# A change to a kernel

A Trainium2 kernel in Tile for eight cores. Each change is traced through the code before it is run; then its result is given, and at the end why.

## The inputs

From the reference program:

~~~python
D_MODEL = 1024
BATCH = 1
SEQ = 256
DEPTH = 2
D_MIX = D_MODEL
N_MIXERS = 4
D_GROUP = D_MIX // N_MIXERS
HEADS_PER_MIXER = 4
HEAD_DIM = D_GROUP // HEADS_PER_MIXER
POOL_WINDOWS = (2, 4, 8, 16)
CONV_WIDTH = 3
CHUNK = 128
D_FF = 2816
D_IN = D_GROUP * 7
SPLITS = tuple(D_GROUP * i for i in (1, 2, 3, 4, 5, 6))
ALPHA = (2 * DEPTH) ** 0.25
BETA = (8 * DEPTH) ** -0.25
LN_EPS = 1e-5
kernel_name = "hybrid_headgroup_fourier_pool_conv_gmlp_encoder"
_drawn_inputs = setup_float32
def setup_float32(seed: int = 0) -> dict:
    key = jax.random.key(0)
    ks = jax.random.split(key, 24)
    L = DEPTH
    def nrm(k, shape, scale):
        return jax.random.normal(k, shape, jnp.float32) * scale
    return {
        "x": nrm(ks[0], (BATCH, SEQ, D_MODEL), 1.0),
        "ffn1_w_gate": nrm(ks[1], (L, D_MODEL, D_FF), D_MODEL ** -0.5),
        "ffn1_w_up": nrm(ks[2], (L, D_MODEL, D_FF), D_MODEL ** -0.5),
        "ffn1_w_down": nrm(ks[3], (L, D_FF, D_MODEL), BETA * D_FF ** -0.5),
        "ln1_g": 1.0 + nrm(ks[4], (L, D_MODEL), 0.05),
        "ln1_b": nrm(ks[5], (L, D_MODEL), 0.02),
        "mix_w_in": nrm(ks[6], (L, D_MODEL, D_IN), D_MODEL ** -0.5),
        "pool_w": nrm(ks[7], (L, HEADS_PER_MIXER, HEAD_DIM, HEAD_DIM), HEAD_DIM ** -0.5),
        "pool_scale": 1.0 + nrm(ks[8], (L, D_GROUP), 0.1),
        "conv_w": nrm(ks[9], (L, CONV_WIDTH, D_GROUP), CONV_WIDTH ** -0.5),
        "gmlp_ln_g": 1.0 + nrm(ks[10], (L, D_GROUP), 0.05),
        "gmlp_ln_b": nrm(ks[11], (L, D_GROUP), 0.02),
        "gmlp_w_s": nrm(ks[12], (L, HEADS_PER_MIXER, CHUNK, CHUNK), CHUNK ** -0.5),
        "gmlp_b_s": 1.0 + nrm(ks[13], (L, HEADS_PER_MIXER, CHUNK), 0.02),
        "mix_w_out": nrm(ks[14], (L, D_MIX, D_MODEL), BETA * D_MIX ** -0.5),
        "ln2_g": 1.0 + nrm(ks[15], (L, D_MODEL), 0.05),
        "ln2_b": nrm(ks[16], (L, D_MODEL), 0.02),
        "ffn2_w_gate": nrm(ks[17], (L, D_MODEL, D_FF), D_MODEL ** -0.5),
        "ffn2_w_up": nrm(ks[18], (L, D_MODEL, D_FF), D_MODEL ** -0.5),
        "ffn2_w_down": nrm(ks[19], (L, D_FF, D_MODEL), BETA * D_FF ** -0.5),
        "ln3_g": 1.0 + nrm(ks[20], (L, D_MODEL), 0.05),
        "ln3_b": nrm(ks[21], (L, D_MODEL), 0.02),
    }
def setup_float32(seed=0):
    import zlib
    import numpy as np
    out = dict(_drawn_inputs(seed))
    spreads = {}
    factors = {'pool_scale': 10.966, 'gmlp_ln_g': 17.499, 'gmlp_ln_b': 43.366, 'gmlp_b_s': 22.001}
    for name, (base, spread) in spreads.items():
        noise = np.random.default_rng([zlib.crc32(name.encode()), seed]).standard_normal(out[name].shape)
        drawn = base * np.exp(spread * noise) if base else spread * noise
        out[name] = __import__('jax').numpy.asarray(drawn.astype(out[name].dtype))
    for name, factor in factors.items():
        out[name] = (out[name] * factor).astype(out[name].dtype)
    return out
def setup_inputs():
    return {k: jnp.asarray(v).astype(jnp.bfloat16) for k, v in setup_float32(0).items()}
~~~

## The kernel

This version passes the check below. Parts that the changes do not touch are left out, as marked.

~~~python
import numpy as np
import ml_dtypes
from concourse import mybir
import concourse.bass as bass
BF = mybir.dt.bfloat16
F32 = mybir.dt.float32
AF = mybir.ActivationFunctionType
ALU = mybir.AluOpType
ENG = mybir.EngineType
DEPTH = 2
D = 1024
FF = 352
FT = ((0, 128), (128, 128), (256, 96))
ALPHA = (2 * DEPTH) ** 0.25
EPS = 1e-5
GROUP = [list(range(8))]
NB = 6
YSPLIT = {(0, 1): 64, (1, 0): 64, (3, 1): 64, (4, 0): 64, (5, 1): 64}
ZSPLIT = {(1, 0): 64, (4, 0): 64}
def input_shard_spec():
    ax = ("core_a", "core_b", "hbm")
    return {
        "ffn1_w_gate": (None, None, ax),
        "ffn1_w_up": (None, None, ax),
        "ffn1_w_down": (None, ax, None),
        "ffn2_w_gate": (None, None, ax),
        "ffn2_w_up": (None, None, ax),
        "ffn2_w_down": (None, ax, None),
    }
# ... lines 30 to 54 left out
def kernel(tc, ins, outs):
    nc = tc.nc
    V, A, G, PE, SP = nc.vector, nc.scalar, nc.gpsimd, nc.tensor, nc.sync
# ... lines 58 to 71 left out
    LNS = ("ln1", "ln2", "ln3")
    with tc.sbuf_pool(name="w", bufs=1) as wp, tc.sbuf_pool(name="xb", bufs=1) as xp, \
            tc.sbuf_pool(name="tmp", bufs=2) as tp, tc.psum_pool(name="ps", bufs=1) as pp:
        def T(shape, dt, name):
            return wp.tile(shape, dt, name=name)
        def psum(shape, dt, tag, bufs, name):
            return pp.tile(shape, dt, tag=tag, bufs=bufs, name=name)
        def gu_bank(shape, name, dt=F32):
            return psum(shape, dt, "gu", 3, name)
        def misc_bank(shape, name, dt=F32):
            return psum(shape, dt, "misc", 3, name)
        state = {"anchor": None}
        def load(dst, src):
            ins_ = SP.dma_start(out=dst, in_=src)
            if state["anchor"] is not None:
                tc.add_manual_dep(
                    ins_.ins, state["anchor"].ins.name,
                    mybir.DependencyInfo(mybir.DependencyClass.Sync, mybir.DependencyReason.DATA), reason="pace")
            return ins_
        identb = T([128, 128], BF, "identb")
# ... lines 92 to 99 left out
        wd = [T([128, 3, D], BF, f"wd{i}") for i in range(4)]
        def ffn_loads(i):
            l, nm = i // 2, ("ffn1", "ffn2")[i % 2]
            g = ins[nm + "_w_gate"][l].rearrange("(k p) f -> p k f", p=128)
            u = ins[nm + "_w_up"][l].rearrange("(k p) f -> p k f", p=128)
            dn = ins[nm + "_w_down"][l]
            r = []
            for k in range(0, 8, 2):
                r.append(lambda k=k: load(wg[i][:, k:k + 2, :], g[:, k:k + 2, :]))
                r.append(lambda k=k: load(wu[i][:, k:k + 2, :], u[:, k:k + 2, :]))
            r.append(lambda: load(wd[i][:, 0, :], dn[0:128, :]))
            r.append(lambda: load(wd[i][:, 1, :], dn[128:256, :]))
            r.append(lambda: load(wd[i][0:96, 2, :], dn[256:352, :]))
            return r
        wap = [T([128, 8, 128], BF, f"wap{l}") for l in range(DEPTH)]
# ... lines 115 to 132 left out
        def mix_loads(l):
            wi = ins["mix_w_in"][l].rearrange("(k p) c -> p k c", p=128)
            wo_d = ins["mix_w_out"][l].rearrange("(m r) d -> m r d", m=4)
            r = []
            r.append(lambda: load(wap[l][:, :, 0:64], wi[:, :, bass.ds(grp * 64, 64)]))
            r.append(lambda: load(wap[l][:, :, 64:128], wi[:, :, bass.ds(grp * 64 + 256, 64)]))
            for q in range(4):
                r.append(lambda q=q: load(wt[l][:, :, 32 * q:32 * q + 32], wi[:, :, bass.ds(pid * 32 + 256 * (q + 2), 32)]))
            for k in range(0, 8, 4):
                r.append(lambda k=k: load(wn[l][:, k:k + 4, 96:352], wi[:, k:k + 4, 1536:1792]))
            for p, m in enumerate((2, 0, 1, 3)):
                r.append(lambda p=p, m=m: load(wo[l][32 * p:32 * p + 32, :],
                                               wo_d[m:m + 1, bass.ds(pid * 32, 32), :].rearrange("o r d -> (o r) d")))
            return r
# ... lines 147 to 178 left out
        small.append((pw[64:128, :, :], ins["pool_w"][:, bass.ds(ggrp, 1), :, bass.ds(gpar * 32, 32)].rearrange("l o c j -> (o c) l j")))
        small.append((psc[64:128, :, :], ins["pool_scale"][None, :, bass.ds(gpid * 32, 32)].to_broadcast([64, DEPTH, 32])))
        for dst, src in small:
            G.dma_start(out=dst, in_=src)
        V.memset(selx[:], 0.0)
        for t in wnf:
            V.memset(t[:, 8 * 352:], 0.0)
        for t in (*wgf, *wuf):
            V.memset(t[:, 8 * FF:8 * FF + 32], 0.0)
        for t in (fold[1], *convd, *qall, *vn, zc, cctm):
            G.memset(t[:], 0.0)
        ml0, ml1 = mix_loads(0), mix_loads(1)
        big = ffn_loads(0) + ml0[:7]
        for i, f in enumerate(big):
            f()
        late = []
        late.append((wsr[:], ins["gmlp_w_s"][:, bass.ds(grp, 1), :, :].rearrange("l o q k -> (o q) l k")))
        late.append((cw[32:64, :, :], ins["conv_w"][:, :, bass.ds(pid * 32, 32)].rearrange("l k c -> c l k")))
        late.append((bse[0:1, :, :], ins["gmlp_b_s"][:, bass.ds(grp, 1), :].rearrange("l o q -> o l q")))
        late.append((gmg[:], ins["gmlp_ln_g"][None, :, bass.ds(pid * 32, 32)].to_broadcast([128, DEPTH, 32])))
        late.append((gmb[:], ins["gmlp_ln_b"][None, :, bass.ds(pid * 32, 32)].to_broadcast([128, DEPTH, 32])))
        queue = [ml0[7]] + [lambda d=d: load(*d) for d in late]
        queue += [lambda: load(dseq[:], dft_seq[:, :].rearrange("(t p) c -> p t c", p=128)),
                 lambda: load(band[:], bands[bass.ds(grp, 1), :, :].rearrange("o (t p) c -> p (o t) c", p=128))]
        queue += ml0[8:] + ffn_loads(1)
        f2 = ffn_loads(2)
        queue += f2 + ml1 + ffn_loads(3)
        def pace(anchor, n):
            state["anchor"] = anchor
            for _ in range(n):
                if queue:
                    queue.pop(0)()
        corrg = [T([128, 2, 384], BF, f"corrg{i}") for i in range(2)]
        corrm = T([128, 512], BF, "corrm")
        lnown = T([128, 12], F32, "lnown")
        def bufs(shape, dt, nm):
            return [[xp.tile(shape, dt, name=f"{nm}{b}{h}") for h in range(2)] for b in range(NB)]
        def two(shape, dt, nm):
            t = [[xp.tile(shape, dt, name=f"{nm}{b}{h}") for h in range(2)] for b in range(2)]
            return [t[b % 2] for b in range(NB)]
        def cut(t, n):
            return [(t[:, 8 * c:8 * c + 8 * n].rearrange("p (r f) -> p r f", r=8), c, n) for c in range(0, 128, n)]
        ysend, yrecv = two([128, 8 * 128], BF, "ys"), bufs([128, 8 * 128], BF, "yr")
        zsend = two([128, 128], BF, "zs")
        zbuf = bufs([128, 8 * 128], BF, "zr")
        ypieces = {(b, h): (cut(ysend[b][h], YSPLIT.get((b, h), 128)), cut(yrecv[b][h], YSPLIT.get((b, h), 128)))
                   for b in range(NB) for h in range(2)}
        zpieces = {(b, h): cut(zbuf[b][h], ZSPLIT.get((b, h), 128)) for b in range(NB) for h in range(2)}
        zrecv = [[zbuf[b][h][:].rearrange("p (r f) -> p r f", r=8) for h in range(2)] for b in range(NB)]
        ssend, srecv = two([128, 2], F32, "ss"), bufs([128, 8, 2], F32, "sr")
        ends = [(0, 0, 128), (1, 0, 64), (1, 64, 64)]
        osend = [xp.tile([n, 128], BF, name=f"os{i}") for i, (h, c, n) in enumerate(ends)]
        orecv = [xp.tile([n, 8, 128], BF, name=f"or{i}") for i, (h, c, n) in enumerate(ends)]
        esend = [xp.tile([n, 2], F32, name=f"es{i}") for i, (h, c, n) in enumerate(ends)]
        erecv = [xp.tile([n, 8, 2], F32, name=f"er{i}") for i, (h, c, n) in enumerate(ends)]
        shared = [t[:] for g_ in (yrecv, zbuf[:NB - 1], srecv[:NB - 1], [orecv, erecv]) for r in g_ for t in r]
        xt0 = xp.tile([128, 8, 256], BF, name="xt0")
        xres = [[xp.tile([128, 128], BF, name=f"xres{p}{h}") for h in range(2)] for p in range(2)]
        rows = [[xp.tile([128, 128], BF, name=f"rows{p}{h}") for h in range(2)] for p in range(2)]
        rbc = [[xp.tile([128, 128], BF, name=f"rbc{p}{h}") for h in range(2)] for p in range(2)]
        rs = [xp.tile([128, 1], F32, name=f"rs{h}") for h in range(2)]
        rsb = [xp.tile([128, 1], BF, name=f"rsb{h}") for h in range(2)]
        epsv = [xp.tile([128, 1], F32, name=f"epsv{h}") for h in range(2)]
        with tc.collective(replica_groups=GROUP, shared_outs=shared, sems=45) as cc, \
                tc.manual_schedule(engines={ENG.PE, ENG.DVE, ENG.Activation, ENG.Pool}):
            sem_i = [0]
            def exchange(dst, src, **kw):
                s = cc.sems[sem_i[0]]
                sem_i[0] += 1
                inc = cc.remote_dma_broadcast_einops(dst, src, remote_sem=s, **kw)
                cc.wait_inc(s, inc, acquire=[dst])
            def all_gather(dst, src):
                exchange(dst, src, repeat="R p f -> S p R f")
            def all_to_all(dst, src):
                exchange(dst, src, rearrange="R p S f -> S p R f")
            def warm_up(n):
                w = misc_bank([128, 512], "wps")
                for i in range(n):
                    PE.matmul(w[:], warm[:, 0:128], warm[:], start=True, stop=True)
            def initial():
                for h in range(2):
                    for kk in range(0, 8, 4):
                        t = misc_bank([128, 4, 128], "tps", BF)
                        for k in range(4):
                            PE.transpose(t[:, k, :], xn[:, h, (kk + k) * 128:(kk + k + 1) * 128], identb[:])
                        if kk:
                            A.activation(xt0[:, kk:kk + 4, 128 * h:128 * h + 128], t[:], AF.Copy)
                        else:
                            V.tensor_copy(xt0[:, kk:kk + 4, 128 * h:128 * h + 128], t[:])
            def prep_own():
                for h in range(2):
                    V.tensor_copy(xres[1][h][:].rearrange("p (o t) -> p o t", o=1), xt0[:, bass.ds(vpid, 1), 128 * h:128 * h + 128])
                o = misc_bank([128, 12], "ops")
                PE.matmul(o[:], lnr[:], ownsel[:], start=True, stop=True)
                V.tensor_copy(lnown[:], o[:])
            def prep_ln():
                t = gu_bank([128, 96], "tps", BF)
                PE.transpose(t[:], lnr[:], identb[0:96, 0:96])
                tv = t[:].rearrange("p (j q l k) -> p j l q k", j=3, q=2, l=DEPTH)
                for l in range(DEPTH):
                    V.tensor_copy(gbx[:, 3 * l:3 * l + 3, :, :], tv[:, :, l])
                V.tensor_copy(selx[:, 0:5, 2:4], ownsel[:, 0:10].rearrange("p (a q) -> p a q", q=2))
                for q in range(2):
                    V.tensor_copy(own_bc[:, q, :], ownsel[:, 10 + q:11 + q].to_broadcast([96, 128]))
            def prep_corrx():
                for a0, n in ((0, 4), (4, 2)):
                    t = psum([128, 4, 128], F32, "y", 2, "cps")
                    for a in range(n):
                        PE.matmul(t[:, a, :], selx[:, a0 + a, :], lnr[:], start=True, stop=True)
                    A.activation(corrx[:, a0:a0 + n, :], t[:, 0:n, :], AF.Copy)
            def prep_mix_small(l):
                if l:
                    G.tensor_copy(fold[l][0:64, 0:64], fold[0][0:64, 0:64])
                G.tensor_tensor(fold[l][64:128, 64:96], pw[64:128, l, :], psc[64:128, l, :], ALU.mult)
            def prep_mix_conv(l):
                cwf = tp.tile([64, 3], F32, name="cwf")
                G.tensor_copy(cwf[32:64, :], cw[32:64, l, :])
                for k in range(3):
                    G.tensor_scalar(convd[l][32:64, k, 0:32], identb[32:64, 32:64], cwf[32:64, k:k + 1], None, ALU.mult)
            class Fold:
                def __init__(self, l, bank):
                    self.l, self.bank = l, bank
                def t(self, kk):
                    t = self.bank([128, 4, 128], "tps", dt=BF)
                    for k in range(4):
                        PE.transpose(t[:, k, :], wap[self.l][:, kk + k, :], identb[:])
                    self.w = tp.tile([128, 4, 128], BF, name="wapt")
                    A.activation(self.w[:], t[:], AF.Copy)
                def m(self, kk):
                    f = self.bank([128, 4, 96], "fps")
                    for k in range(4):
                        PE.matmul(f[:, k, :], self.w[:, k, :], fold[self.l][:], start=True, stop=True)
                    if self.l == 0 and kk:
                        V.tensor_copy(wn[self.l][:, kk:kk + 4, 0:96], f[:])
                    else:
                        A.activation(wn[self.l][:, kk:kk + 4, 0:96], f[:], AF.Copy)
            def prep_mix_ws(l):
                t = psum([128, 128], BF, "y" if l else "misc", 2 if l else 3, "tps")
                PE.transpose(t[:], wsr[:, l, :], identb[:])
                A.activation(wst[l][:], t[:], AF.Copy)
            def y_bank(shape, name):
                return psum(shape, F32, "y", 2, name)
            def down_send(b, h, lhs, rhs, nk, scale, order, banks, mid=None, pre=None):
                src, dst = ypieces[b, h]
                ys = [[banks[2 * i + q]([128, 4, n], "yps") for q in range(2)] for i, (_, c, n) in enumerate(src)]
                first = None
                for k, i in order:
                    if mid is not None and k == nk - 1:
                        mid()
                        mid = None
                    _, c, n = src[i]
                    for q in range(2):
                        for d in range(4):
                            m = PE.matmul(ys[i][q][:, d, :], lhs(k, 4 * q + d), rhs(k)[:, c:c + n], start=(k == 0 and d == 0), stop=(k == nk - 1 and d == 3))
                            first = first or m
                if pre is not None:
                    pre()
                for i, (v, c, n) in enumerate(src):
                    V.tensor_scalar(v[:, 0:4, :], ys[i][0][:], scale, None, ALU.mult)
                    A.activation(v[:, 4:8, :], ys[i][1][:], AF.Copy, scale=scale)
                    all_to_all(dst[i][0], v)
                return first
            class Red:
                def __init__(self, b, h, j, l, corr_prev, end=None):
                    self.b, self.h, self.j, self.l, self.cp, self.end = b, h, j, l, corr_prev, end
                    self.c, self.n = (0, 128) if end is None else ends[end][1:]
                    self.pairs = {}
                def pair(self):
                    for v, c, n in ypieces[self.b, self.h][1]:
                        t = tp.tile([128, 4, n], BF, name=f"pair{n}")
                        V.tensor_tensor(t[:], v[:, 0:4, :], v[:, 4:8, :], ALU.add)
                        self.pairs[c] = t
                def sums(self, send=True, moments=True):
                    b, h, p = self.b, self.h, (self.b + 1) % 2
                    self.z, first = [], None
                    for _, c0, n0 in (zpieces[b, h] if self.end is None else [(None, self.c, self.n)]):
                        z = misc_bank([128, n0], "zps")
                        m = PE.matmul(z[:], identb[:], xres[p][h][:, c0:c0 + n0], start=True, stop=False)
                        first = first or m
                        if self.cp is not None:
                            PE.matmul(z[:], corrx[:, self.cp, :], rows[p][h][:, c0:c0 + n0], start=False, stop=False)
                        ys = [(v, c, n) for v, c, n in ypieces[b, h][1] if c0 <= c < c0 + n0]
                        for v, c, n in ys:
                            v, m = (self.pairs[c], 4) if c in self.pairs else (v, 8)
                            for r in range(m):
                                PE.matmul(z[:, c - c0:c - c0 + n], identb[:], v[:, r, :], start=False, stop=(r == m - 1 and c + n == c0 + n0))
                        self.z.append((z, c0, n0))
                        if self.end is None:
                            A.activation(zsend[b][h][:, c0:c0 + n0], z[:], AF.Copy, scale=lnown[:, self.col():self.col() + 1])
                    self.zb = tp.tile([128, 2, 128], BF, name="zb")
                    if send:
                        self.send()
                    if moments:
                        self.moments()
                    return first
                def col(self):
                    return 4 * self.j + 2 * self.l
                def moments(self):
                    for z, c, n in self.z:
                        A.activation(self.zb[:, 0, c:c + n], z[:], AF.Copy)
                        A.activation(self.zb[:, 1, c:c + n], z[:], AF.Square)
                        if self.end is not None:
                            A.activation(zsend[self.b][self.h][:, c:c + n], z[:], AF.Copy, scale=lnown[:, self.col():self.col() + 1])
                def send(self):
                    b, h = self.b, self.h
                    if self.end is None:
                        for v, c, n in zpieces[b, h]:
                            all_gather(v, zsend[b][h][:, c:c + n])
                def stats(self):
                    b, h, c, n = self.b, self.h, self.c, self.n
                    snd, rcv = (ssend[b][h], srecv[b][h]) if self.end is None else (esend[self.end], erecv[self.end])
                    s = misc_bank([n, 2], "sps")
                    for i in range(2):
                        PE.matmul(s[:, i:i + 1], self.zb[:, i, c:c + n], ones_b[:], start=True, stop=True)
                    V.tensor_copy(snd[:], s[:])
                    all_gather(rcv[:], snd[:])
            def chain_steps(b, h):
                st = tp.tile([128, 2], F32, name="st")
                V.tensor_reduce(st[:], srecv[b][h][:].rearrange("p r s -> p s r"), mybir.AxisListType.X, ALU.add)
                yield
                msq = tp.tile([128, 1], F32, name="msq")
                V.scalar_tensor_tensor(msq[:], st[:, 0:1], st[:, 0:1], epsln[:], ALU.mult, ALU.subtract)
                yield
                var = tp.tile([128, 1], F32, name="var")
                V.tensor_tensor(var[:], st[:, 1:2], msq[:], ALU.subtract)
                G.tensor_tensor(rs[h][:], var[:], mhalf[:], ALU.pow)
                yield
                V.tensor_scalar(lm[h][:, 0:1], st[:, 0:1], -1.0, None, ALU.mult)
                V.tensor_scalar(epsv[h][:], var[:], EPS, None, ALU.mult)
                yield
                V.tensor_tensor(lm[h][:, 1:2], var[:], rs[h][:], ALU.mult)
                V.scalar_tensor_tensor(lm[h][:, 2:3], st[:, 0:1], -1.0, rs[h][:], ALU.mult, ALU.mult)
                V.tensor_copy(rsb[h][:], rs[h][:])
            def run(*gens):
                gens = list(gens)
                while gens:
                    gens = [g for g in gens if next(g, gens) is not gens]
            def chain(b, h):
                run(chain_steps(b, h))
            def chain_bc(b, h):
                p = b % 2
                t = misc_bank([128, 128], "bps")
                first = PE.matmul(t[:], lm[h][:], identb[:], start=True, stop=True)
                A.activation(rows[p][h][:], t[:], AF.Copy)
                t = misc_bank([128, 128], "bps")
                PE.matmul(t[:], rsb[h][:].to_broadcast([128, 128]), identb[:], start=True, stop=True)
                V.tensor_copy(rbc[p][h][:], t[:])
                return first
            def residual(b, h):
                p = b % 2
                V.tensor_tensor(xres[p][h][:], zsend[b][h][:], rbc[p][h][:], ALU.mult)
            class Ffn:
                def __init__(self, b, i):
                    self.b, self.i, self.g, self.ht, self.e = b, i, {}, {}, {}
                def mm(self, h, t, j, ps=None):
                    f0, fn = FT[t]
                    zs = zpieces[self.b - 1, h]
                    ps = range(len(zs)) if ps is None else ps
                    if (h, t) not in self.g:
                        self.g[h, t] = gu_bank([128, 2, 128], "gps")
                    g, w = self.g[h, t], (wgf, wuf)[j][self.i]
                    first = None
                    for i in ps:
                        z, c, n = zs[i]
                        for k in range(8):
                            m = PE.matmul(g[:, j, c:c + n], w[:, k * FF + f0:k * FF + f0 + 128], z[:, k, :], start=(i == 0 and j == 0 and k == 0), stop=False)
                            first = first or m
                    return first
                def gu(self, h, t, ps=None):
                    m = self.mm(h, t, 0, ps)
                    self.mm(h, t, 1, ps)
                    return m
                def corr_mm(self, t, bank=misc_bank):
                    f0 = FT[t][0]
                    c = bank([128, 2, 2], "gbps")
                    first = None
                    for j, w in enumerate((wgf, wuf)):
                        for k in range(8):
                            m = PE.matmul(c[:, j, :], w[self.i][:, k * FF + f0:k * FF + f0 + 128], gbx[:, self.b - 1, :, k], start=(j == 0 and k == 0), stop=(j == 1 and k == 7))
                            first = first or m
                    V.tensor_copy(cct[t][:, :, 0:2], c[:])
                    return first
                def corr_t(self, t0, n):
                    c = psum([128, 2, 2, 128], F32, "y", 2, "cps")
                    for t in range(n):
                        for j in range(2):
                            PE.matmul(c[:, j, t, :], cct[t0 + t][:, j, :], identb[:], start=(t == 0 and j == 0), stop=(t == n - 1 and j == 1))
                    A.activation(corrg[self.b % 2][:, :, 128 * t0:128 * (t0 + n)].rearrange("p j (t c) -> p j t c", c=128), c[:, :, 0:n, :], AF.Copy)
                def prep_corr(self):
                    for t in range(3):
                        self.corr_mm(t)
                    self.corr_t(0, 2)
                    self.corr_t(2, 1)
                def corr(self, h, t):
                    f0, fn = FT[t]
                    p = (self.b - 1) % 2
                    for j in range(2):
                        PE.matmul(self.g[h, t][:, j, :], corrg[self.b % 2][:, j, 128 * t:128 * t + 128], rows[p][h][:], start=False, stop=(j == 1))
                def ep(self, h, t):
                    f0, fn = FT[t]
                    p = (self.b - 1) % 2
                    if h not in self.ht:
                        self.ht[h] = tp.tile([128, 3, 128], BF, name="ht")
                    g = self.g.pop((h, t))
                    tg = tp.tile([128, 128], BF, name=f"tg{t}")
                    tu = tp.tile([128, 128], BF, name=f"tu{t}")
                    sg = tp.tile([128, 128], BF, name=f"sg{t}")
                    V.tensor_tensor(tg[0:fn, :], g[0:fn, 0, :], rbc[p][h][0:fn, :], ALU.mult)
                    A.activation(sg[0:fn, :], tg[0:fn, :], AF.Silu)
                    V.tensor_tensor(tu[0:fn, :], g[0:fn, 1, :], rbc[p][h][0:fn, :], ALU.mult)
                    self.e[t] = (tu, sg)
                def ht_(self, h, t):
                    fn = FT[t][1]
                    tu, sg = self.e.pop(t)
                    V.tensor_tensor(self.ht[h][0:fn, t, :], tu[0:fn, :], sg[0:fn, :], ALU.mult)
                def first_gu(self, h, ks):
                    i = self.i
                    if ks[0] == 0:
                        self.g[h] = [(misc_bank if h else gu_bank)([128, 2, 128], "gps0") for _ in range(3)]
                    for t, (f0, fn) in enumerate(FT):
                        for j in range(2):
                            for k in ks:
                                PE.matmul(self.g[h][t][0:fn, j, :], wg[i][:, k, f0:f0 + fn] if j == 0 else wu[i][:, k, f0:f0 + fn],
                                          xt0[:, k, 128 * h:128 * h + 128], start=(k == 0 and j == 0), stop=(k == 7 and j == 1))
                def first_ep(self, h):
                    ht = tp.tile([128, 3, 128], BF, name="ht")
                    self.ht[h] = ht
                    for t, (f0, fn) in enumerate(FT):
                        sg = tp.tile([128, 128], BF, name=f"sg{t}")
                        g = self.g[h][t]
                        A.activation(sg[0:fn, :], g[0:fn, 0, :], AF.Silu)
                        V.tensor_tensor(ht[0:fn, t, :], g[0:fn, 1, :], sg[0:fn, :], ALU.mult)
                def down(self, h, mid=None, pre=None):
                    ht, i = self.ht[h], self.i
                    if (self.b, h) in YSPLIT:
                        order, banks = ((0, 0), (0, 1), (1, 0), (2, 0), (1, 1), (2, 1)), (y_bank, y_bank, gu_bank, gu_bank)
                    else:
                        order, banks = ((0, 0), (1, 0), (2, 0)), (y_bank, y_bank)
                    return down_send(self.b, h, lambda k, d: wd[i][0:FT[k][1], k, d * 128:(d + 1) * 128],
                                     lambda k: ht[0:FT[k][1], k, :], 3, 0.5 / ALPHA, order, banks, mid, pre)
                def first_half(self, n1, n2, extra, early):
                    p = self.b - 1
                    c0 = chain_steps(p, 0)
                    pace(self.corr_mm(0), n1)
                    next(c0)
                    next(c0)
                    self.corr_mm(1)
                    next(c0)
                    next(c0)
                    self.corr_mm(2)
                    self.corr_t(0, 2)
                    run(c0)
                    early.pair()
                    self.gu(0, 0)
                    chain_bc(p, 0)
                    self.corr_t(2, 1)
                    early.sums()
                    self.mm(0, 1, 0)
                    self.corr(0, 0)
                    self.ep(0, 0)
                    self.mm(0, 1, 1)
                    self.corr(0, 1)
                    early.stats()
                    extra[0]()
                    self.ep(0, 1)
                    self.ht_(0, 0)
                    pace(self.gu(0, 2), n2)
                    self.corr(0, 2)
                    self.ht_(0, 1)
                    self.ep(0, 2)
                    self.mm(1, 0, 0)
                    extra[1]()
                    self.ht_(0, 2)
                    self.down(0, pre=lambda: chain(p, 1))
                    residual(p, 0)
                def second_half(self, red, n1, n2, mid):
                    p = self.b - 1
                    self.mm(1, 0, 1)
                    chain_bc(p, 1)
                    self.mm(1, 1, 0)
                    self.corr(1, 0)
                    self.ep(1, 0)
                    pace(self.mm(1, 1, 1), n1)
                    self.corr(1, 1)
                    mid[0]()
                    self.ep(1, 1)
                    self.ht_(1, 0)
                    self.mm(1, 2, 0)
                    self.ht_(1, 1)
                    red.pair()
                    mid[1]()
                    self.mm(1, 2, 1)
                    self.corr(1, 2)
                    red.sums(moments=False)
                    self.ep(1, 2)
                    red.moments()
                    self.ht_(1, 2)
                    pace(self.down(1, mid=red.stats), n2)
                    residual(p, 1)
                def half(self, h, red, n1, n2, mid=(), pre=None):
                    mid = list(mid)
                    def between():
                        if mid:
                            mid.pop(0)()
                    split = len(zpieces[self.b - 1, h]) > 1
                    if (h, 0) in self.g:
                        pace(self.mm(h, 0, 1), n1)
                    else:
                        pace(self.gu(h, 0, (0,)), n1)
                        chain(self.b - 1, h)
                    if pre is not None:
                        pre()
                    between()
                    self.gu(h, 1, (0,))
                    if split:
                        self.gu(h, 2, (0,))
                        self.gu(h, 0, (1,))
                    chain_bc(self.b - 1, h)
                    if red is not None:
                        red.pair()
                    between()
                    if split:
                        self.gu(h, 1, (1,))
                    up = (1,) if split else (0,)
                    self.mm(h, 2, 0, up)
                    self.corr(h, 0)
                    self.ep(h, 0)
                    self.corr(h, 1)
                    self.mm(h, 2, 1, up)
                    self.corr(h, 2)
                    self.ep(h, 1)
                    self.ht_(h, 0)
                    if red is not None:
                        red.sums(moments=False)
                    self.ep(h, 2)
                    if red is not None:
                        red.moments()
                    self.ht_(h, 1)
                    self.ht_(h, 2)
                    c1 = None
                    if h == 0:
                        self.mm(1, 0, 0)
                        c1 = chain_steps(self.b - 1, 1)
                        for _ in range(4):
                            next(c1)
                    pace(self.down(h, mid=red.stats if red is not None else None), n2)
                    if c1 is not None:
                        run(c1)
                    residual(self.b - 1, h)
            class Mix:
                def __init__(self, b, l):
                    self.b, self.l, self.n, self.t, self.gbu, self.y, self.yt = b, l, {}, {}, {}, {}, {}
                def projt(self, h):
                    l, z = self.l, zrecv[self.b - 1][h]
                    t = gu_bank([128, 128], "tpp") if h == 0 else psum([128, 128], F32, "y", 2, "tpp")
                    first = None
                    for k in range(8):
                        m = PE.matmul(t[:], wt[l][:, k, :], z[:, k, :], start=(k == 0), stop=False)
                        first = first or m
                    self.t[h] = t
                    return first
                def prep_corr(self, ts=range(4), bank=misc_bank):
                    l = self.l
                    c = bank([128, 4, 2], "gbps") if ts[0] == 0 else self.cc
                    self.cc = c
                    for t in ts:
                        for k in range(8):
                            w = wt[l][:, k, :] if t == 0 else wnf[l][:, k * 352 + 128 * (t - 1):k * 352 + 128 * t]
                            PE.matmul(c[:, t, :], w, gbx[:, self.b - 1, :, k], start=(t == 0 and k == 0), stop=(t == ts[-1] and k == 7 and t == 3))
                    return c
                def prep_corr_e(self, c):
                    V.tensor_copy(cctm[:, :, 0, 0:2], c[:])
                def prep_corr_t(self):
                    c = misc_bank([128, 4, 128], "cps")
                    for t in range(4):
                        PE.matmul(c[:, t, :], cctm[:, t, 0, :], identb[:], start=(t == 0), stop=(t == 3))
                    A.activation(corrm[:], c[:], AF.Copy)
                def projn(self, h, ks=range(8)):
                    l, z = self.l, zrecv[self.b - 1][h]
                    n = gu_bank([128, 352], "nps") if ks[0] == 0 else self.n[h]
                    first = None
                    for k in ks:
                        m = PE.matmul(n[:], z[:, k, :], wn[l][:, k, :], start=(k == 0), stop=False)
                        first = first or m
                    self.n[h] = n
                    return first
                def ep_mm(self, h):
                    l, p = self.l, (self.b - 1) % 2
                    PE.matmul(self.n[h][:], rows[p][h][:], corrm[:, 128:480], start=False, stop=True)
                    PE.matmul(self.t[h][:], corrm[:, 0:128], rows[p][h][:], start=False, stop=True)
                def ep(self, h):
                    l, p = self.l, (self.b - 1) % 2
                    n, t = self.n.pop(h), self.t.pop(h)
                    bst = tp.tile([128, 6], F32, name="bst")
                    V.bn_stats(bst[:], n[:, 96:352])
                    A.activation(qall[h][:, 32:416].rearrange("p (a c) -> p a c", c=128)[:, :, 0:32],
                                 n[:, 0:96].rearrange("p (a c) -> p a c", c=32), AF.Copy, scale=rs[h][:])
                    tt = tp.tile([128, 128], BF, name=f"tt{h}")
                    mv = tp.tile([128, 2], F32, name="mv")
                    if h:
                        V.tensor_tensor(tt[:], t[:], rbc[p][h][:], ALU.mult)
                    yield
                    V.bn_aggr(mv[:], bst[:])
                    yield
                    ve = tp.tile([128, 1], F32, name="ve")
                    V.tensor_tensor(ve[:], mv[:, 1:2], epsv[h][:], ALU.add)
                    fv = tp.tile([128, 1], F32, name="fv")
                    G.tensor_tensor(fv[:], ve[:], mhalf[:], ALU.pow)
                    yield
                    if not h:
                        V.tensor_tensor(tt[:], t[:], rbc[p][h][:], ALU.mult)
                    hs = tp.tile([64, 128], BF, name="hs")
                    A.activation(hs[32:64, :], tt[64:96, :], AF.Copy)
                    vt = tp.tile([128, 32], F32, name="vt")
                    V.scalar_tensor_tensor(vt[:], n[:, bass.ds(vpid * 32 + 96, 32)], mv[:, 0:1], gmg[:, l, :], ALU.subtract, ALU.mult)
                    yield
                    V.tensor_tensor(zc[32:64, 1 + 128 * h:129 + 128 * h], tt[32:64, :], hs[32:64, :], ALU.mult)
                    V.scalar_tensor_tensor(vn[h][:, 96:128], vt[:], fv[:], gmb[:, l, :], ALU.mult, ALU.add)
                    yield
                    G.memset(tt[32:64, :], 1.0)
                    G.memset(tt[64:96, :], 1.0)
                    self.gbu[h] = tt
                def fill_bank(self, late=False):
                    self.fb = gu_bank([128, 512], "fps2") if late else psum([128, 512], F32, "y", 2, "fps2")
                def fill(self, n):
                    for i in range(n):
                        PE.matmul(self.fb[:], warm[:, 0:128], warm[:], start=True, stop=True)
                def out_a(self, h, s):
                    l = self.l
                    c = slice(128 * h, 128 * h + 128)
                    if s == 0:
                        self.y[h] = misc_bank([128, 128], "yp")
                        PE.matmul(self.y[h][:], e_bs[:], bse[:, l, :], start=True, stop=False)
                    y = self.y[h]
                    PE.matmul(y[:], qall[s][:, 0:128], dseq[:, s, 128 * h:128 * h + 128], start=False, stop=False)
                    PE.matmul(y[:], qall[s][:, 128:256], dseq[:, s, 256 + 128 * h:384 + 128 * h], start=False, stop=False)
                    PE.matmul(y[:], qall[s][:, 224:352], band[:, s, c], start=False, stop=False)
                def out_b(self, h):
                    l, y = self.l, self.y[h]
                    for k in range(3):
                        PE.matmul(y[:], convd[l][:, k, :], zc[:, k + 128 * h:k + 128 * h + 128], start=False, stop=False)
                    PE.matmul(y[:], vn[h][:], wst[l][:], start=False, stop=True)
                    yt = tp.tile([128, 128], BF, name="yt")
                    V.tensor_tensor(yt[:], y[:], self.gbu[h][:], ALU.mult)
                    self.yt[h] = yt
                def down(self, h):
                    l, yt = self.l, self.yt[h]
                    n = len(ypieces[self.b, h][0])
                    return down_send(self.b, h, lambda k, d: wo[l][:, d * 128:(d + 1) * 128], lambda k: yt[:], 1, 1.0 / ALPHA,
                                     [(0, i) for i in range(n)], (gu_bank, misc_bank) if h else (y_bank, y_bank, gu_bank, gu_bank))
            warm_up(5)
            initial()
# ... lines 731 to 739 left out
            f0.first_gu(1, (6, 7))
            f0.first_ep(1)
            f0.down(0)
            prep_mix_small(0)
            prep_own()
            fd = Fold(0, misc_bank)
            fd.t(0)
            pace(f0.down(1), 1)
            fd.m(0)
            prep_ln()
            fd.t(4)
            r0, pend = Red(0, 0, 0, 0, None), Red(0, 1, 0, 0, None)
            mx = Mix(1, 0)
            pace(r0.sums(), 5)
            mx.prep_corr((0, 2), gu_bank)
            fd.m(4)
            pend.sums(False)
            r0.stats()
            pend.send()
            cc_ = mx.prep_corr((1, 3))
            b = 1
            for l in range(DEPTH):
                if l:
                    mx = Mix(b, l)
                if l:
                    cc_ = mx.prep_corr()
                pace(mx.projt(0), l or 9)
                c0, c1 = chain_steps(b - 1, 0), chain_steps(b - 1, 1)
                if l == 0:
                    mx.prep_corr_e(cc_)
                    pend.stats()
                    mx.prep_corr_t()
                    prep_mix_ws(0)
                next(c0)
                if l:
                    mx.prep_corr_e(cc_)
                    run(c0)
                else:
                    run(c0)
                    run(c1)
                if l:
                    mx.prep_corr_t()
                    pend.sums()
                    mx.projn(0, range(5))
                    pend.stats()
                    chain_bc(b - 1, 0)
                    mx.projn(0, range(5, 8))
                    mx.fill_bank()
                    mx.ep_mm(0)
                    e0, e1 = mx.ep(0), mx.ep(1)
                    pace(mx.projt(1), 4)
                    c1 = chain_steps(b - 1, 1)
                    for g in (e0, c1, c1, e0, c1, e0, c1, e0):
                        next(g)
                    run(c1)
                    run(e0)
                    mx.projn(1, range(7))
                    chain_bc(b - 1, 1)
                    mx.projn(1, (7,))
                else:
                    prep_mix_conv(0)
                    mx.projn(0)
                    chain_bc(b - 1, 0)
                    mx.fill_bank()
                    pace(mx.projt(1), 3)
                    mx.ep_mm(0)
                    e0, e1 = mx.ep(0), mx.ep(1)
                    for _ in range(3):
                        next(e0)
                    pace(mx.projn(1, range(4)), 2)
                    chain_bc(b - 1, 1)
                    next(e0)
                    mx.projn(1, range(4, 8))
                mx.ep_mm(1)
                for _ in range(3):
                    next(e1)
                run(e0)
# ... lines 817 to 819 left out
                if l:
                    mx.fill(2)
                else:
                    prep_corrx()
                mx.out_a(0, 1)
                mx.out_a(1, 1)
                mx.out_b(0)
                mx.out_b(1)
                mx.down(0)
                mx.down(1)
                if not l:
                    prep_mix_conv(1)
# ... lines 832 to 836 left out
                if l:
                    f.corr_mm(0, y_bank)
                mx.fill(2)
                if not l:
                    f.corr_mm(0, y_bank)
                ra.sums()
                f.corr_mm(1, y_bank)
                rb.sums(False)
                ra.stats()
                rb.send()
                f.corr_mm(2, y_bank)
                if not l:
                    prep_mix_small(1)
                b += 1
                pend = None
                prev = DEPTH + l
                blocks = [(2 * l + 1, 2, l)]
                if l + 1 < DEPTH:
                    blocks.append((2 * l + 2, 0, l + 1))
                for n, (i, j, ll) in enumerate(blocks):
                    last = i == 3
                    extra = [] if n else [lambda: f.corr_t(0, 2), lambda: f.corr_t(2, 1)]
                    if len(blocks) > 1 and n == 1:
                        fd = Fold(l + 1, misc_bank)
                        extra = [lambda: fd.t(0), lambda: fd.m(0), lambda: fd.t(4), lambda: (fd.m(4), prep_mix_ws(l + 1))]
                    if n:
                        f.first_half(4, 4, extra, pend)
                    else:
                        f.half(0, None, 8, 2, extra[:2], rb.stats)
                    red = Red(b, 0, j, ll, prev, 0 if last else None)
                    if n:
                        f.second_half(red, 8, 2, extra[2:])
                    else:
                        f.half(1, red, 4, 0, extra[2:])
                    pend = Red(b, 1, j, ll, prev, 1 if last else None)
                    prev = DEPTH * j + ll
                    b += 1
                    if n + 1 < len(blocks):
                        f = Ffn(b, blocks[n + 1][0])
            gb_bc = xp.tile([128, 2, 128], F32, name="gb_bc")
            t = misc_bank([128, 2, 128], "tps")
            for q in range(2):
                PE.matmul(t[:, q, :], own_bc[:, q, :], lnr[:], start=(q == 0), stop=(q == 1))
            A.activation(gb_bc[:], t[:], AF.Copy)
            def finish(e):
                h, c, n = ends[e]
                zt = gu_bank([n, 128], "ops")
                PE.matmul(zt[:], zsend[NB - 1][h][:, c:c + n], identb[:], start=True, stop=True)
                yield
                st = tp.tile([128, 2], F32, name="st")
                V.tensor_reduce(st[0:n, :], erecv[e][:].rearrange("p r s -> p s r"), mybir.AxisListType.X, ALU.add)
                yield
                msq = tp.tile([128, 1], F32, name="msq")
                V.scalar_tensor_tensor(msq[0:n, :], st[0:n, 0:1], st[0:n, 0:1], epsln[0:n, :], ALU.mult, ALU.subtract)
                yield
                var = tp.tile([128, 1], F32, name="var")
                V.tensor_tensor(var[0:n, :], st[0:n, 1:2], msq[0:n, :], ALU.subtract)
                rstd = tp.tile([128, 1], F32, name="rstd")
                G.tensor_tensor(rstd[0:n, :], var[0:n, :], mhalf[0:n, :], ALU.pow)
                nm = tp.tile([128, 1], F32, name="nm")
                V.tensor_scalar(nm[0:n, :], st[0:n, 0:1], -1.0, None, ALU.mult)
                yield
                w = tp.tile([128, 128], F32, name="wl")
# ... lines 900 to 904 left out
            mx.fill(3)
            r1, r2 = pend, Red(pend.b, 1, pend.j, pend.l, pend.cp, 2)
            r1.sums()
            r2.sums()
            r1.stats()
            r2.stats()
            all_gather(orecv[0][:], osend[0][:])
            f1, f2 = finish(1), finish(2)
            for f in (f1, f2):
                for _ in range(4):
                    next(f)
            for e, f in ((1, f1), (2, f2)):
                run(f)
                all_gather(orecv[e][:], osend[e][:])
            for e, (h, c, n) in enumerate(ends):
                o = SP.dma_start(out=out[0, 128 * h + c:128 * h + c + n, :], in_=orecv[e][:].rearrange("p r c -> p (r c)"))
                if e == 0:
                    tc.add_manual_dep(o.ins, state["last"].ins.name,
                                      mybir.DependencyInfo(mybir.DependencyClass.Sync, mybir.DependencyReason.DATA), reason="pace")
~~~

## The check

Each version is built for the chip and then run in the instruction-level simulator with its race detector on. The run must end, and the outputs must be finite and agree with the reference within bounds. A version can fail by a data race, a semaphore race, a deadlock, NaN or inf, wrong values, a read of memory that it has not written, or a refusal by the build. The simulator fills memory that was never written with NaN and refuses most reads of bytes that still belong to an earlier tile. Tile gives a tile its slot at its first write; tiles of one tag take their slots in the order in which the code first writes them, while other ready work may be reordered; a deadlock over slots is found when the kernel is built.

## Change 1, to the kernel above

~~~diff
--- before.py
+++ after.py
@@ -202,7 +202,8 @@
                  lambda: load(band[:], bands[bass.ds(grp, 1), :, :].rearrange("o (t p) c -> p (o t) c", p=128))]
         queue += ml0[8:] + ffn_loads(1)
         f2 = ffn_loads(2)
-        queue += f2 + ml1 + ffn_loads(3)
+        f3 = ffn_loads(3)
+        queue += f2 + ml1[:8] + f3[:6] + ml1[8:] + f3[6:]
         def pace(anchor, n):
             state["anchor"] = anchor
             for _ in range(n):
@@ -313,7 +314,7 @@
                     else:
                         A.activation(wn[self.l][:, kk:kk + 4, 0:96], f[:], AF.Copy)
             def prep_mix_ws(l):
-                t = psum([128, 128], BF, "y" if l else "misc", 2 if l else 3, "tps")
+                t = misc_bank([128, 128], "tps", BF)
                 PE.transpose(t[:], wsr[:, l, :], identb[:])
                 A.activation(wst[l][:], t[:], AF.Copy)
             def y_bank(shape, name):
@@ -519,7 +520,7 @@
                 def first_half(self, n1, n2, extra, early):
                     p = self.b - 1
                     c0 = chain_steps(p, 0)
-                    pace(self.corr_mm(0), n1)
+                    self.corr_mm(0)
                     next(c0)
                     next(c0)
                     self.corr_mm(1)
@@ -529,7 +530,7 @@
                     self.corr_t(0, 2)
                     run(c0)
                     early.pair()
-                    self.gu(0, 0)
+                    pace(self.gu(0, 0), n1)
                     chain_bc(p, 0)
                     self.corr_t(2, 1)
                     early.sums()
@@ -555,25 +556,24 @@
                     p = self.b - 1
                     self.mm(1, 0, 1)
                     chain_bc(p, 1)
-                    self.mm(1, 1, 0)
+                    pace(self.mm(1, 1, 0), n1)
                     self.corr(1, 0)
+                    mid[0]()
                     self.ep(1, 0)
-                    pace(self.mm(1, 1, 1), n1)
+                    self.mm(1, 1, 1)
                     self.corr(1, 1)
-                    mid[0]()
                     self.ep(1, 1)
                     self.ht_(1, 0)
                     self.mm(1, 2, 0)
                     self.ht_(1, 1)
                     red.pair()
-                    mid[1]()
                     self.mm(1, 2, 1)
                     self.corr(1, 2)
                     red.sums(moments=False)
                     self.ep(1, 2)
                     red.moments()
                     self.ht_(1, 2)
-                    pace(self.down(1, mid=red.stats), n2)
+                    pace(self.down(1, mid=lambda: (mid[1](), red.stats())), n2)
                     residual(p, 1)
                 def half(self, h, red, n1, n2, mid=(), pre=None):
                     mid = list(mid)
@@ -763,7 +763,7 @@
                     mx = Mix(b, l)
                 if l:
                     cc_ = mx.prep_corr()
-                pace(mx.projt(0), l or 9)
+                pace(mx.projt(0), 4 if l else 9)
                 c0, c1 = chain_steps(b - 1, 0), chain_steps(b - 1, 1)
                 if l == 0:
                     mx.prep_corr_e(cc_)
@@ -787,7 +787,7 @@
                     mx.fill_bank()
                     mx.ep_mm(0)
                     e0, e1 = mx.ep(0), mx.ep(1)
-                    pace(mx.projt(1), 4)
+                    pace(mx.projt(1), 5)
                     c1 = chain_steps(b - 1, 1)
                     for g in (e0, c1, c1, e0, c1, e0, c1, e0):
                         next(g)
@@ -860,12 +860,12 @@
                         fd = Fold(l + 1, misc_bank)
                         extra = [lambda: fd.t(0), lambda: fd.m(0), lambda: fd.t(4), lambda: (fd.m(4), prep_mix_ws(l + 1))]
                     if n:
-                        f.first_half(4, 4, extra, pend)
+                        f.first_half(2, 6, extra, pend)
                     else:
                         f.half(0, None, 8, 2, extra[:2], rb.stats)
                     red = Red(b, 0, j, ll, prev, 0 if last else None)
                     if n:
-                        f.second_half(red, 8, 2, extra[2:])
+                        f.second_half(red, 6, 0, extra[2:])
                     else:
                         f.half(1, red, 4, 0, extra[2:])
                     pend = Red(b, 1, j, ll, prev, 1 if last else None)
~~~

### Trace

1. Hunks in the diff's order.
- H1: load queue becomes `f2 + ml1[:8] + f3[:6] + ml1[8:] + f3[6:]`; touches wap[1], wt[1], wn[1], wo[1], wg[3], wu[3], wd[3].
- H2: the transpose tile of `prep_mix_ws` goes from tag "y" to tag "misc" (3 slots) for l=1; l=0 is unchanged.
- H3: in `first_half` the n1 pace moves from `corr_mm(0)` to `gu(0, 0)`.
- H4: in `second_half` the n1 pace moves to `mm(1, 1, 0)`; `mid[0]` (`fd.t(4)`) moves up; `mid[1]` (`fd.m(4)`, `prep_mix_ws(1)`) moves into the `mid` of `down(1)`, before `red.stats()`.
- H5, H6: layer 1 paces at `projt(0)` 1→4 and `projt(1)` 4→5.
- H7: `first_half(2, 6)`, `second_half(red, 6, 0)`.

2. Queue indices. `mix_loads` gives 2 (wap) + 4 (wt) + 2 (wn) + 4 (wo) = 12 entries; `ffn_loads` gives 8 + 3 = 11. The head is ml0[7], 5 late loads, dseq, band = 8 entries, then ml0[8:] = 4, f1 = 11, f2 = 11: positions 1-34. New order: ml1[:8] at 35-42 (wap 35-36, wt 37-40, wn 41-42), f3[:6] at 43-48, wo[1] at 49-52, f3[6:] at 53-57 (wg k6-7, wu k6-7, wd 0, 1, 2). The total stays 57. Old order: ml1 at 35-46, f3 at 47-57.

3. Pops before the changed block. The printed calls are 1 (`f0.down(1)`), 5, 9, 3, 2 = 20; `f.half(0, None, 8, 2)` adds 10, giving 30; `f.half(1, red, 4, 0)` adds 4, giving 34. Lines 731-739, 817-819 and 832-836 are left out and may hold paces; call their count x. The printed count ends exactly at the end of f2 (34), just before block i=2 first reads wg[2] in `corr_mm(0)`.

Check against the old constants with x=0: first_half 4+4 → 42, second_half 8+2 → 52, layer 1 1+4 → 57. The queue empties exactly. New: 2+6 → 42, 6+0 → 48, 4+5 → 57. The total popped by `projt(1)` of layer 1 is the same, and any x > 0 only makes each load earlier.

4. Is any load now issued after its first reader in program order? With x=0:
- wg[2], wu[2], wd[2] (24-34) are all popped before `first_half`. Moving the n1 pace later does not touch them. In the old code `corr_mm(0)` was traced before its own pace popped, since it is the argument of `pace`, and it reads `w[self.i]` for all 8 k, so wg[2] and wu[2] were never fed by that pace.
- wap[1] (35, 36): popped at `pace(self.gu(0, 0), n1)` with n1=2; the first reader is `extra[0]()` = `fd.t(0)`, later in `first_half`. Both halves, columns 0:64 and 64:128, are covered, with no entry to spare.
- wt[1], wn[1] columns 96:352 (37-42): popped at `pace(self.gu(0, 2), n2)`; first read by `mx.prep_corr()` in layer 1. `fd.m` writes columns 0:96 of wn[1], and `fd.m(4)` still runs inside `second_half`, before that read.
- wo[1] (49-52): popped at `pace(mx.projt(0), 4)`; the reader is `mx.down(0)`, later.
- f3 (43-48, 53-57): the last is popped at `pace(mx.projt(1), 5)`; the first printed reader is `f.corr_mm(0, y_bank)` after `mx.down(1)`.
Every reader follows its load.

5. Can a pace edge close a cycle? Each load waits on its anchor matmul. The anchors `gu(0,0)`, `gu(0,2)`, `mm(1,1,0)` read wgf[2] and z pieces; `projt` reads wt[1], loaded under the earlier anchor `gu(0,2)`. `mm` returns `first`, a real matmul, so the anchor has an `.ins`. No anchor reads what its own loads write, and anchors rise in PE program order, so SP never waits behind a later PE instruction. With n2=0 `pace` only sets the anchor and pops nothing.

6. "misc" slots through `second_half` (b=3, h=1), 3 slots. `chain_bc(p, 1)` takes two tiles, read at once by the ACT copy to `rows` and the DVE copy to `rbc`. `fd.t(4)` takes one, [128, 4, 128] bf16 = 1024 B per partition, read by `A.activation(self.w[:], t[:], AF.Copy)` right after. `red.sums(moments=False)` takes zps: (3, 0) is not in ZSPLIT, so one tile [128, 128]. Its last readers are in `red.moments()`, traced before `down(1)`. Inside `mid`: fps [128, 4, 96] fp32 = 1536 B, read by the ACT copy to wn[1]; tps [128, 128] bf16 = 256 B, read by the copy to `wst[1]`; sps, read by `V.tensor_copy(snd[:], s[:])`. At worst zps, fps and tps are live and sps waits for zps. The readers of zps are ACT instructions that depend on matmuls traced before sps. All later misc tiles (`prep_corr`'s gbps onward) wait on readers already issued. The slot waits resolve.

7. Why does H2 matter beside H4? (3, 1) is in YSPLIT, so `down(1)` uses banks `(y_bank, y_bank, gu_bank, gu_bank)` with order (0,0), (0,1), (1,0), (2,0), .... `mid()` fires at k == 2, after both "y" tiles were first written at (0,0) and while they await (2,0). A third "y" tile there would wait on readers behind itself on PE; H2 takes the tile from "misc", so "y" holds two tiles in two slots.

8. "gu" slots, 3. g(1,0), g(1,1), g(1,2) are popped by `ep`; the order of their first writes is unchanged. The two gu tiles of `down(1)` are first written at (0,1) and need g(1,0) and g(1,1) released by the `ep` reads on DVE, traced earlier. `Fold(l + 1, misc_bank)` uses no gu tile. Nothing changes here.

9. Do the new `start=True` matmuls disturb open groups? The Trainium skill, PSUM — Partial Sum Buffer, states that a first matmul clears the written-bits of the whole bank on the quadrants it writes. `fd.m(4)` and the transpose write misc tiles, each a live tile in its own bank, while the four yps groups stay in "y" and "gu" banks. Within fps each `f[:, k, :]` is a single start-and-stop matmul with no accumulation. `fd.t(4)` falls between `corr(1, 0)` and `ep(1, 0)`, also in a separate bank. The open sums keep their bits.

10. wapt, pool tp, 2 slots. `fd.t(0)` writes the first, `fd.m(0)` reads it in `first_half`; `fd.t(4)` writes the second and sets `self.w`; `fd.m(4)` reads it inside `down(1)`. No other wapt write lies between. `fold[1]` was written by `prep_mix_small(1)` earlier, `wsr` by a late load at position 2, and `wst[1]` is read in `out_b` of layer 1. ACT neighbours: the wapt copy precedes the Silu of `ep(1, 0)` and needs only earlier PE work; the wn and wst copies follow the moments and precede the yps copies. Operands are PSUM to SBUF on ACT as before.

11. Semaphores: the number and order of `exchange` calls are unchanged; `red.stats()` still runs once inside `down(1)`, before the all-to-alls.

12. No fault was found. The riskiest new access is `fd.t(0)` reading wap[1], closed by `pace(self.gu(0, 0), n1)` with `first_half(2, 6, ...)` popping positions 35 and 36. The next is the extra PSUM tile inside `down(1)`, closed by `t = misc_bank([128, 128], "tps", BF)`. The version is expected to pass.

Verdict before the run: it passes the check (chance of passing: 88 in 100).

### Result

The version passed the check.

## Why change 1 passed

A near version deadlocked:

~~~text
concourse.bass_interp.DeadlockException: Deadlock detected!
Tile tps_1785 (needed by I-1786, InstMatmult from kernel.py::318) is waiting for a slot of tag 'y' of pool 'ps' (bufs=2); all of that tag's slots are held by yps_1751, yps_1752.
If the tiles on a line above must be live at the same time, raise bufs= for their tag or give some of them another tag.
Core 0, ins I-1787, InstActivation from kernel.py::319 deadlocked waiting for instruction I-1786, InstMatmult from kernel.py::318 to complete in instruction I-1787
Core 0, ins I-1789, InstMatmult from kernel.py::393 deadlocked waiting for instruction I-1786, InstMatmult from kernel.py::318 to start in instruction I-1789
[cut]
~~~

From that version to this one:

~~~diff
--- before.py
+++ after.py
@@ -315,5 +315,5 @@
                         A.activation(wn[self.l][:, kk:kk + 4, 0:96], f[:], AF.Copy)
             def prep_mix_ws(l):
-                t = psum([128, 128], BF, "y" if l else "misc", 2 if l else 3, "tps")
+                t = misc_bank([128, 128], "tps", BF)
                 PE.transpose(t[:], wsr[:, l, :], identb[:])
                 A.activation(wst[l][:], t[:], AF.Copy)
~~~

The weak point is the move of `mid[1]` into `down(1, mid=lambda: (mid[1](), red.stats()))`. For b=3, (3, 1) is in YSPLIT, so piece 0 holds both slots of tag "y". With order `(0, 0), (0, 1), (1, 0), (2, 0)`, `mid()` fires at `k == nk - 1`. That is after both "y" tiles were first written and before their last matmuls. Their readers, `V.tensor_scalar` and `A.activation`, come only after the loop.

The rule comes from the code and the message: a new tile needs a free slot of its tag, and PE keeps the traced order under `tc.manual_schedule`.

The near version kept `"y" if l else "misc"`. Its message shows tps_1785, needed by the transpose I-1786, waiting on tag 'y' (bufs=2), held by yps_1751 and yps_1752. The copy I-1787 and the later matmul I-1789 wait on I-1786. A slot deadlock of this kind is found at build and gives no program.

`t = misc_bank([128, 128], "tps", BF)` closes it. In "misc" (3 slots) zps, fps, tps and sps follow each other, and zps is released by `red.moments()`, traced before `down(1)`.

The "y" line was safe in the original kernel because `mid[1]()` ran before `self.mm(1, 2, 1)`, ahead of the yps tiles of `down(1)`. The pass is a simulator result; the chip was not run.

The trace in hindsight. The forecast was right. Step 7 decided it: it found both "y" slots held when `mid()` fires and named the move to "misc" as the closing line; step 6 checked the 3 "misc" slots. Step 12 ranked this risk second, behind wap[1], while the near run failed on it. Steps 3 and 4 rested on left-out lines: the unknown pace count x, the link of wgf, wuf, wnf to wg, wu, wn, and the making of `f` before `f.corr_mm(0, y_bank)`. The pass settles for the simulator that each load precedes its reader and that the pace edges close no cycle.

To carry over. When work that allocates a PSUM tile is moved into a callback inside an open accumulation loop, count the tiles of its tag already written whose readers are traced later. If they fill bufs while all of them still await matmuls traced later, and PE keeps the traced order under `tc.manual_schedule`, the new tile waits on instructions queued behind it.
